# A change to a kernel

A Trainium2 kernel in raw Bass. Each change is traced through the code before it is run; then its result is given, and at the end why.

## The inputs

From the reference program:

~~~python
D_MODEL = 1024
BATCH = 1
SEQ = 1024
DEPTH = 1
CTX_LEN = 256
GRID_W = 64
ROPE_BASE = 10000.0
NORM_EPS = 1e-6
DA_HEADS = 4
DA_QK_DIM = 64
DA_V_DIM = 2 * DA_QK_DIM
DA_WIDTH = DA_HEADS * DA_V_DIM
Q_BLOCK = 128
GLA_HEADS = 4
GLA_K_DIM = 64
GLA_V_DIM = 128
GLA_WIDTH = GLA_HEADS * GLA_V_DIM
GLA_GATE_RANK = 16
GLA_GATE_TAU = 16.0
GLA_CHUNK = 64
MIX_WIDTH = DA_WIDTH + GLA_WIDTH
IN_PROJ_SIZES = (DA_HEADS * 2 * DA_QK_DIM, DA_HEADS * 2 * DA_QK_DIM, DA_WIDTH,
                 GLA_HEADS * GLA_K_DIM, GLA_HEADS * GLA_K_DIM, GLA_WIDTH, GLA_WIDTH,
                 GLA_GATE_RANK, GLA_GATE_RANK)
IN_PROJ_DIM = sum(IN_PROJ_SIZES)
N_GROUPS = 4
EXPERTS_PER_GROUP = 8
N_EXPERTS = N_GROUPS * EXPERTS_PER_GROUP
TOP_K = 2
EXPERT_HIDDEN = 512
DISPATCH_BLOCK = 128
D_RNN = 1024
RNN_BLOCKS = 8
RNN_BLOCK_W = D_RNN // RNN_BLOCKS
CONV_W = 4
LRU_C = 8.0
N_HEADS = 8
QK_NOPE = 128
QK_ROPE = 64
QK_DIM = QK_NOPE + QK_ROPE
V_DIM = 128
Q_LORA = 256
KV_LORA = 256
def setup_inputs(seed=0):
    out = dict(first_inputs(seed))
    for name, value in second_inputs(seed + 1).items():
        if name != "x":
            out[name + "_2"] = value
    return out
def setup_inputs(seed=0):
    import zlib
    import numpy as np
    out = dict(_drawn_inputs(seed))
    spreads = {}
    factors = {'norm_mix_g': 3.309,
     'norm_ffn_g': 3.288,
     'da_lambda': 6.051,
     'da_subln_g': 3.209,
     'gla_gate_b': 2.945,
     'gla_norm_g': 5.729,
     'router_group_b': 8.0,
     'router_expert_b': 4.739,
     'lru_ba_2': 46.541,
     'lru_bx_2': 33.235,
     'q_norm_g_2': 4.217,
     'qk_norm_q_g_2': 3.609,
     'qk_norm_k_g_2': 4.458,
     'router_bg_2': 13.088,
     'router_be_2': 4.722}
    for name, (base, spread) in spreads.items():
        noise = np.random.default_rng([zlib.crc32(name.encode()), seed]).standard_normal(out[name].shape)
        drawn = base * np.exp(spread * noise) if base else spread * noise
        out[name] = jnp.asarray(drawn.astype(out[name].dtype))
    for name, factor in factors.items():
        out[name] = (out[name] * factor).astype(out[name].dtype)
    return out
~~~

## The kernel

This version passes the check below. Parts that the changes do not touch are left out, as marked.

~~~python
from contextlib import ExitStack
from itertools import accumulate
import numpy as np
import concourse.bass as bass
from concourse import mybir
P = 128
F32 = mybir.dt.float32
F32R = mybir.dt.float32r
I32 = mybir.dt.int32
U32 = mybir.dt.uint32
ALU = mybir.AluOpType
ACT = mybir.ActivationFunctionType
AX_X = mybir.AxisListType.X
BANK = 512
D = 1024
KD = D // P
T = 1024
TT = T // P
# ... lines 19 to 21 left out
        self.eng, self.sem, self.n, self.base = eng, sem, 0, 0
    def mark(self, ins):
        ins.then_inc(self.sem, 1)
        self.n += 1
    def settle(self):
        self.eng.wait_ge(self.sem, self.base + self.n)
    def link(self, ins):
        self.mark(ins)
        self.settle()
# ... lines 31 to 34 left out
        self.nc, self.ctx, self.stage_sems = nc, ctx, []
        self.first, self.early = ExitStack(), ExitStack()
    def sem(self, name):
        s = self.nc.alloc_semaphore(name)
        self.stage_sems.append(s)
        return s
# ... lines 41 to 44 left out
    def keep(self, name, shape, dt=F32):
        return self.ctx.enter_context(self.nc.sbuf_tensor(name, shape, dt))
# ... lines 47 to 52 left out
    core.ident = core.keep("ident", [P, P])
    core.eps = core.keep("eps", [P, 1])
    core.ones = core.keep("ones", [P, P])
    core.chunk_incl = core.keep("chunk_incl", [P, P])
    core.chunk_suffix = core.keep("chunk_suffix", [P, P])
    core.before = core.keep("before", [P, P])
    core.causal = core.keep("causal", [P, P])
def column_rows(inp):
    rows = lambda a: a.rearrange("(n p) -> n p", p=P)
    first = [("b_ada", rows(inp["b_ada"][0])[0:2 * KD]), ("norm_mix_g", rows(inp["norm_mix_g"][0])),
             ("c", rows(inp["c"][0])), ("c_ctx", rows(inp["c_ctx"]))]
# ... lines 64 to 103 left out
    turned = core.sem("open_turned")
    half_a, half_v = core.sem("open_half_a"), core.sem("open_half_v")
# ... lines 106 to 118 left out
        sb = lambda name, shape: ctx.enter_context(nc.sbuf_tensor("open_" + name, shape, F32))
        slab = sb("slab", [P, KD, RUN])
        xt = sb("xt", [P, n, D])
        ht = sb("ht", [P, 2, KD, P])
# ... lines 123 to 125 left out
        st = sb("st", [P, n, 4])
        ps = ctx.enter_context(nc.psum_tensor("open_ps", [P, BANKS, BANK], F32))
        ps_c = ctx.enter_context(nc.psum_tensor("open_ps_c", [P, BANK], F32))
# ... lines 129 to 185 left out
                def turn_rows_of(j):
                    total = rows_at[j][1].shape[1]
                    pe.wait_ge(v_loaded[j], 16 * len(rows_at[j][0]))
                    nc.tensor.transpose(ps_v[:, j, 0:total], flat[j][0:total, :], core.ident[0:total, 0:total]) \
                        .then_inc(v_turned, 1)
# ... lines 191 to 249 left out
                def root(i):
                    act.wait_ge(squared, i + 1)
                    nc.scalar.activation(st[:, i, 1:2], st[:, i, 0:1], ACT.Sqrt, scale=1.0 / D,
                                         bias=core.eps[:]).then_inc(root_ready, 1)
# ... lines 254 to 285 left out
                def normalise(i):
                    dve.wait_ge(root_ready, i + 1)
                    ch.link(V.reciprocal(st[:, i, 2:3], st[:, i, 1:2]))
                    V.tensor_scalar(xt[:, i], xt[:, i], st[:, i, 2:3], None, ALU.mult).then_inc(xn_ready, 1)
# ... lines 290 to 347 left out
def pair(core, ctx, name, shape, side="left"):
# ... lines 349 to 357 left out
def keep_running(core, dst, count):
    for _ in range(count):
        core.nc.tensor.matmul(dst, core.ident[:], core.ones[:], start=True, stop=True)
# ... lines 361 to 364 left out
        last = nc.tensor.matmul(dst, a_high, b_high, start=False, stop=(k == len(terms) - 1))
# ... lines 366 to 368 left out
def linear(core, name, h, kc, tokens, w, out, features_first, n_slabs, tail=0, S=512):
# ... lines 370 to 394 left out
        ps = ctx.enter_context(nc.psum_tensor(f"{name}_ps", [P, BUF, BANK], F32))
# ... lines 396 to 541 left out
    S, BUF, PARTS = BANK, 4, 4
# ... lines 543 to 566 left out
    turned, placed = core.sem("inproj_turned"), core.sem("inproj_placed")
# ... lines 568 to 573 left out
        sb = lambda n, sh: ctx.enter_context(nc.sbuf_tensor(f"inproj_{n}", sh, F32))
# ... lines 575 to 580 left out
        ps = ctx.enter_context(nc.psum_tensor("inproj_ps", [P, BUF, BANK], F32))
        ps_r = ctx.enter_context(nc.psum_tensor("inproj_ps_r", [P, BANK], F32))
        ps_t = ctx.enter_context(nc.psum_tensor("inproj_ps_t", [P, 2, BANK], F32))
# ... lines 584 to 756 left out
    core.v1, core.at1 = place_columns(core, "v1", tables[0])
    core.v2, core.at2 = place_columns(core, "v2", tables[1])
    core.mods = core.keep_early("mods", [P, 2, 2 * KD])
    core.mix_scale = core.keep_early("mix_scale", [P, 2, KD])
    core.cond = core.keep_early("cond", [P, KD, LANE])
    core.pick_wide = core.keep_early("pick_wide", [P, P])
    with ExitStack() as ctx:
        n_ctx = inp["ctx"].shape[1] // P
        hT = pair(core, ctx, "h1T", [P, KD, (n_ctx + TT) * P], side="right")
        shift = [core.mods[:, j, 0:KD] for j in range(2)]
        tiles = [(inp["ctx"][0, i * P:(i + 1) * P, :], core.mix_scale[:, 1], shift[1]) for i in range(n_ctx)]
# ... lines 768 to 774 left out
def diff_attention(core, inp, proj, qT, kT, mix, beyond_rows, early):
# ... lines 776 to 781 left out
    with ExitStack() as ctx:
        sb = lambda n, s, d=F32: ctx.enter_context(nc.sbuf_tensor("da_" + n, s, d))
# ... lines 784 to 790 left out
        small_in = core.sem("da_small_in")
# ... lines 792 to 808 left out
        G = len(GROUPS)
        assert G == 3
        TURN_LAG, WEIGH_LAG = 2, 3
        with ExitStack() as c2:
            s2 = lambda n, s, d=F32: c2.enter_context(nc.sbuf_tensor("da_" + n, s, d))
# ... lines 814 to 993 left out
def turn_normed(core, name, o, sums, g, mix):
    nc = core.nc
    H = o.shape[2]
    high, low = mix
    rooted, own = core.sem(f"{name}_rooted"), core.sem(f"{name}_dve")
    scaled, turned = core.sem(f"{name}_scaled"), core.sem(f"{name}_turned")
    high_done, low_done = core.sem(f"{name}_high_done"), core.sem(f"{name}_low_done")
    with ExitStack() as ctx:
        ps = ctx.enter_context(nc.psum_tensor(f"{name}_ps", [P, 3, BANK], F32))
# ... lines 1003 to 1051 left out
        sb = lambda n, s: ctx.enter_context(core.nc.sbuf_tensor("gla_" + n, s, F32, side="right"))
        HK = GLA_H * GLA_K
        self.inp, self.proj, self.low_rank = inp, proj, low_rank
# ... lines 1055 to 1059 left out
        self.small_in = core.sem("gla_small_in")
# ... lines 1061 to 1076 left out
def gated_linear_attention(core, inp, proj, low_rank, mod_rows, right, early, close_early):
# ... lines 1078 to 1083 left out
    with ExitStack() as ctx:
        sb = lambda n, s, d=F32: ctx.enter_context(nc.sbuf_tensor("gla_" + n, s, d))
# ... lines 1086 to 1090 left out
        g = sb("gain", [P, 1])
        gr = sb("gr", [P, TT, HV])
        x_in, small_in = early.x_in, early.small_in
# ... lines 1094 to 1123 left out
        with ExitStack() as c2:
            s2 = lambda n, s, d=F32: c2.enter_context(nc.sbuf_tensor("gla_" + n, s, d))
# ... lines 1126 to 1371 left out
        turned = core.sem("gla_turned")
# ... lines 1373 to 1380 left out
        with ExitStack() as c2:
            s2 = lambda n, s, d=F32: c2.enter_context(nc.sbuf_tensor("gla_" + n, s, d))
# ... lines 1383 to 1386 left out
            ps_c = c2.enter_context(nc.psum_tensor("gla_ps_c", [P, 2, 2, 2, P], F32))
            ps_o = c2.enter_context(nc.psum_tensor("gla_ps_o", [P, 2, 2, BANK], F32))
            ps_t = c2.enter_context(nc.psum_tensor("gla_ps_t", [P, 2, BANK], F32))
# ... lines 1390 to 1392 left out
            with nc.Block(no_gpsimd_drain=True) as block:
                @block.tensor
                def _(pe):
# ... lines 1396 to 1427 left out
                    def turn(n):
# ... lines 1429 to 1488 left out
                def _(act):
                    nc.scalar.activation(gr[:], gr[:], ACT.Silu).then_inc(silu_done, 1)
                    def root(n):
                        act.wait_ge(o_done, n + 1)
                        if n >= 1:
                            act.wait_ge(squared, n * GLA_H)
                        for h in range(GLA_H):
                            nc.scalar.activation(junk[:, h], head(n, h), ACT.Square, accum_out=st[:, n, 0, h:h + 1]).then_inc(squared, 1)
                        act.wait_ge(squared, (n + 1) * GLA_H)
                        nc.scalar.activation(st[:, n, 1], st[:, n, 0], ACT.Sqrt, scale=1.0 / GLA_V, bias=core.eps[:]) \
                            .then_inc(rooted, 1)
                    def take_high(n):
                        act.wait_ge(turned, n + 1)
# ... lines 1502 to 1519 left out
    def __init__(self, core, ctx, name, G, rt, side="left"):
        sb = lambda n, s, d=F32: ctx.enter_context(core.nc.sbuf_tensor(f"{name}_{n}", s, d, side=side))
        self.G, self.E = G, rt.E
        self.lg = sb("lg", [P, TT, G + rt.E])
# ... lines 1524 to 1526 left out
        self.first, self.beyond = sb("first", [P, rt.E]), sb("beyond", [P, rt.E])
        self.gp = sb("gp", [P, TT, 8])
# ... lines 1529 to 1535 left out
        self.both = sb("both", [P, TT, rt.E])
        self.earlier = sb("earlier", [P, TT + 1, rt.E])
# ... lines 1538 to 1549 left out
class SplitWeights:
    RB, EACH = 3, 2
    def __init__(self, core, name, w):
        self.core, self.name = core, name
# ... lines 1554 to 1558 left out
    def place_raw(self, ctx, side="left"):
        self.raw = ctx.enter_context(self.core.nc.sbuf_tensor(f"{self.name}_raw", [P, self.RB, D], F32, side=side))
    def place(self, ctx, upto, side="left"):
# ... lines 1562 to 1571 left out
        self.core.nc.scalar.copy(self.high[k // self.EACH][:, k % self.EACH], self.raw[:, k % self.RB]).then_inc(self.high_done, 1)
    def split_low(self, dve, k):
# ... lines 1574 to 1580 stand in the diff
    XB, HB = 3, 2
    x_in = [core.sem(f"{name}_x_in{b}") for b in range(XB)]
    small_in = core.sem(f"{name}_small_in")
    gain_in = core.sem(f"{name}_gain_in")
    late_in = core.sem(f"{name}_late_in")
    w_split = weights.split
    done = core.sem(f"{name}_done")
# ... lines 1588 to 1595 stand in the diff
    stored = [core.sem(f"{name}_stored{b}") for b in range(XB)]
    h_stored = [core.sem(f"{name}_h_stored{b}") for b in range(HB)]
    high, low = hT
    with ExitStack() as ctx:
        sb = lambda n, s, d=F32: ctx.enter_context(nc.sbuf_tensor(f"{name}_{n}", s, d))
        if weights.raw is None:
            weights.place_raw(ctx)
        weights.place(ctx, KD)
        raw, w_h, w_l = weights.raw, Joined(weights.high, weights.EACH), Joined(weights.low, weights.EACH)
        xt, yt, ht = sb("x", [P, XB, D]), sb("y", [P, XB, D]), sb("h", [P, HB, D])
# ... lines 1606 to 1611 stand in the diff
            gain_vector, gain = gain[0], sb("gain", [P, D])[:]
        ps = ctx.enter_context(nc.psum_tensor(f"{name}_ps", [P, 2, 2 * BANK], F32))
        ps_t = ctx.enter_context(nc.psum_tensor(f"{name}_ps_t", [P, 2 * BANK], F32))
        ps_l = ctx.enter_context(nc.psum_tensor(f"{name}_ps_l", [P, 2, BANK], F32))
        halves = [slice(h * BANK, (h + 1) * BANK) for h in range(2)]
        with nc.Block(no_gpsimd_drain=True) as block:
            @block.sync
            def _(sp):
                for k in range(weights.asked, KD):
                    weights.load(sp, k)
                for i in range(XB):
                    sp.dma_start(xt[:, i], x[i * P:(i + 1) * P, :]).then_inc(x_in[i], 16)
                for tile, row in late:
# ... lines 1625 to 1634 stand in the diff
            @block.tensor
            def _(pe):
# ... lines 1637 to 1640 left out
                def product_part(i, h, k):
                    for n, (a, b) in enumerate(terms(i, h, k)):
# ... lines 1643 to 1665 stand in the diff
                    keep_running(core, ps[:, 0, 0:P], 14)
                for k in range(KD):
                    pe.wait_ge(w_split, k + 1)
                    for i in range(2):
                        for h in range(2):
# ... lines 1671 to 1694 stand in the diff
                    weights.split_high(act, k)
                def root(i):
                    act.wait_ge(added, i + 1)
                    if i >= 1:
                        act.wait_ge(summed, i)
                    nc.scalar.activation(sq, yt[:, i % XB], ACT.Square, accum_out=st[:, i, 0:1]).then_inc(summed, 1)
                    act.wait_ge(summed, i + 1)
                    nc.scalar.activation(st[:, i, 1:2], st[:, i, 0:1], ACT.Sqrt, scale=1.0 / D, bias=core.eps[:]) \
                        .then_inc(rooted, 1)
                def keep(i):
# ... lines 1705 to 1722 stand in the diff
                for k in range(weights.ready, KD):
                    weights.split_low(dve, k)
                ch = Chain(dve, own)
                wide = lambda a: a.rearrange("p (q k) -> p q k", k=KD)
                def add_up(i):
                    b = i % XB
                    dve.wait_ge(done, i + 1)
                    dve.wait_ge(x_in[b], 16 * (i // XB + 1))
# ... lines 1731 to 1736 stand in the diff
                        y = yt[:, b]
                    V.tensor_tensor(yt[:, b], y, xt[:, b], ALU.add).then_inc(added, 1)
                def normalise(i):
                    b = i % HB
                    dve.wait_ge(rooted, i + 1)
# ... lines 1742 to 1748 stand in the diff
                    scaled = V.scalar_tensor_tensor(h, wide(yt[:, i % XB]), st[:, i, 2:3], wide(gain), ALU.mult, ALU.mult)
                    if shift is None:
                        scaled.then_inc(h_ready, 1)
# ... lines 1752 to 1769 stand in the diff
                    ch.link(V.max(q.gm[:, i], q.gp[:, i]))
                    ch.link(V.max_index(q.gi[:, i], q.gm[:, i], q.gp[:, i]))
                    ch.link(V.tensor_copy(q.gif[:, i:i + 1], q.gi[:, i, 0:1]))
                    ch.link(V.tensor_scalar(q.gsel[:, i], q.idx[:, 0:G], q.gif[:, i:i + 1], None, ALU.is_equal))
                    dve.wait_ge(logits_read, i + 1)
                    ch.link(V.tensor_tensor(q.prod[:], lg[:, i, G:GE].rearrange("p (g e) -> p g e", e=EPG),
                                            q.gsel[:, i].unsqueeze(2).broadcast_to([P, G, EPG]), ALU.mult))
                    ch.link(V.reduce_sum(q.ein[:, i], q.prod[:].rearrange("p g e -> p e g"), AX_X))
                    ch.link(V.max(q.em[:, i], q.ein[:, i]))
                    ch.link(V.max_index(q.ei[:, i], q.em[:, i], q.ein[:, i]))
                    ch.link(V.tensor_copy(q.eif[:, i], q.ei[:, i, 0:2]))
                    ch.link(V.scalar_tensor_tensor(q.eif[:, i], q.gif[:, i:i + 1].broadcast_to([P, 2]), float(EPG), q.eif[:, i],
                                                   ALU.mult, ALU.add))
                    ch.link(V.tensor_tensor(q.picks[:, i], q.idx[:, 0:q.E].unsqueeze(1).broadcast_to([P, 2, q.E]),
                                            q.eif[:, i].unsqueeze(2).broadcast_to([P, 2, q.E]), ALU.is_equal))
                    ch.link(V.tensor_tensor(q.both[:, i], q.picks[:, i, 0], q.picks[:, i, 1], ALU.add))
                    ch.link(V.tensor_tensor(q.earlier[:, i + 1], q.earlier[:, i], q.both[:, i], ALU.add))
# ... lines 1787 to 1812 stand in the diff
                choice.number(nc, rt).then_inc(numbered, 1)
                for i in range(TT):
                    b = i % XB
                    pool.wait_ge(added, i + 1)
                    pool.dma_start(out[i * P:(i + 1) * P, :], yt[:, b]).then_inc(stored[b], 16)
                    pool.wait_ge(h_ready, i + 1)
                    pool.dma_start(rows_out[i * P:(i + 1) * P, :], ht[:, i % HB]).then_inc(h_stored[i % HB], 16)
                for b in range(XB):
                    pool.wait_ge(stored[b], 16 * len(range(b, TT, XB)))
                for b in range(HB):
                    pool.wait_ge(h_stored[b], 16 * len(range(b, TT, HB)))
# ... lines 1824 to 1833 left out
        self.over = beyond_blocks(slots)
        self.steps = -(-(T - slots) // P)
# ... lines 1836 to 1843 left out
def route(core, name, choice, rt, weights):
# ... lines 1845 to 1847 left out
    G, lg = choice.G, choice.lg
# ... lines 1849 to 1854 left out
    with ExitStack() as ctx:
        sb = lambda n, s, d=F32: ctx.enter_context(nc.sbuf_tensor(f"{name}_{n}", s, d))
        idx, tok, own_row, thr = choice.idx, choice.tok, choice.own_row, choice.thr
        first, beyond = choice.first, choice.beyond
        gm, em = choice.gm, choice.em
        picks, both, earlier = choice.picks, choice.both, choice.earlier
        absent, tokf = sb("absent", [P, NB]), sb("tokf", [P, NB])
        gx = sb("gx", [P, TT, G])
# ... lines 1863 to 1876 left out
        bcmp = sb("bcmp", [1, OVER, E])
        bef = sb("bef", [1, OVER])
# ... lines 1879 to 1884 stand in the diff
                weights.load_first(sp)
            @block.gpsimd
# ... lines 1887 to 1889 left out
            def _(pe):
                flat = lambda a: a.rearrange("p t e -> p (t e)")
                nc.tensor.matmul(flat(ps_r[:]), core.before[:], flat(both[:]), start=True, stop=False)
# ... lines 1893 to 1898 stand in the diff
                    last = nc.tensor.matmul(ps_t[:, 0:NE], hot_s[:, n, :], hot_b[:, n, :], start=(n == 0),
# ... lines 1900 to 1908 left out
            def _(dve):
                ch = Chain(dve, own)
                V = nc.vector
                wide = lambda a, n: a.unsqueeze(2).broadcast_to([P, TT, n])
                wide2 = lambda a: a.unsqueeze(2).broadcast_to([P, TT // 2, 2 * NE])
                V.tensor_tensor(gx[:], lg[:, :, 0:G], wide(gm[:, :, 0], G), ALU.subtract).then_inc(shifted, 1)
# ... lines 1915 to 2000 left out
        last = {i % self.RAW: part for i, part in enumerate(self.order)}
# ... lines 2002 to 2046 left out
def expert_lanes(core, name, rt, xn_rows, weights, tables, F, gate, y_rows, ahead):
    nc = core.nc
    KF = F // P
# ... lines 2050 to 2053 left out
    sem = lambda n: core.sem(f"{name}_{n}")
# ... lines 2055 to 2057 left out
    gu_done, silu_done, h_ready = sem("gu_done"), sem("silu_done"), sem("h_ready")
# ... lines 2059 to 2064 left out
    over_h_ready, over_h_turned, over_hT_ready, over_y_done = (sem(f"over_{n}") for n in ("h_ready", "h_turned", "hT_ready", "y_done"))
# ... lines 2066 to 2069 left out
    with ExitStack() as ctx:
        sb = lambda n, s, d=F32: ctx.enter_context(nc.sbuf_tensor(f"{name}_{n}", s, d))
# ... lines 2072 to 2076 left out
        hT = sb("hT", [P, KF, P])
# ... lines 2078 to 2315 left out
def pairs_to_output(core, name, rt, xn_rows, weights, tables, F, y_rows, x_rows, out):
    nc = core.nc
    KF = F // P
# ... lines 2319 to 2331 left out
    h_ready = core.sem(f"{name}_h_ready")
# ... lines 2333 to 2341 left out
    over_h_ready, over_h_turned, over_hT_ready, over_y_done = (core.sem(f"{name}_over_{n}") for n in ("h_ready", "h_turned", "hT_ready", "y_done"))
# ... lines 2343 to 2349 left out
    with ExitStack() as ctx:
        sb = lambda n, s, d=F32: ctx.enter_context(nc.sbuf_tensor(f"{name}_{n}", s, d))
# ... lines 2352 to 2357 left out
        hT = sb("hT", [P, KF, P])
# ... lines 2359 to 2370 left out
        with nc.Block(no_gpsimd_drain=True) as block:
# ... lines 2372 to 2619 left out
            def _(dve):
# ... lines 2621 to 2633 left out
                def copy_h(half, par):
# ... lines 2635 to 2637 left out
                    nc.vector.tensor_copy(hT[:].rearrange("p k t -> p (k t)"), ps_h[:, 0:KF * P]).then_inc(hT_ready, 1)
# ... lines 2639 to 2644 left out
                for counter in (xT_ready[1], y_copied[1], h_ready, hT_ready):
                    dve.sem_inc(counter, 1)
# ... lines 2647 to 2667 left out
                def over_half(j):
# ... lines 2669 to 2676 left out
                    nc.vector.tensor_copy(hT[:].rearrange("p k t -> p (k t)"), ps_h[:, 0:KF * P]).then_inc(over_hT_ready, 1)
# ... lines 2678 to 2683 left out
                for i in range(TT):
                    for z, (added, rest) in enumerate(((first_added, xt[:, i]), (second_added, out_row(i)))):
# ... lines 2686 to 2688 left out
                        nc.vector.scalar_tensor_tensor(out_row(i), y_row(i, z), rt.weight[:, i, z:z + 1], rest, ALU.mult, ALU.add) \
                            .then_inc(added, 1)
def used_blocks(eng, rt):
    return eng.value_load(rt.used[0:1, 0:1], min_val=0, max_val=rt.over)
def in_groups(eng, rt, used, body):
    with eng.Fori(0, rt.over // BEYOND_EACH) as group:
# ... lines 2695 to 2697 left out
def ffn1(core, inp, mix, right, mod_rows, x1, xn, y, x3, s):
    nc = core.nc
    with ExitStack() as ctx:
        core.ctx_keep = lambda n, s, d: ctx.enter_context(nc.sbuf_tensor(n, s, d))
        rt = Routing(core, "rt1", inp["expert_w_gate"].shape[1], SLOTS1)
        router = [inp[n][0] for n in ("router_group_w", "router_expert_w", "router_group_b", "router_expert_b")]
        G = router[0].shape[1]
        F = inp["expert_w_gate"].shape[3]
        weights = [inp[n][0] for n in ("expert_w_gate", "expert_w_up", "expert_w_down")]
        with ExitStack() as c2:
            choice = Choice(core, c2, "pick1", G, rt)
            ctx_rows = ExitStack()
            ffn_rows = ctx_rows.enter_context(nc.sbuf_tensor("ffn_rows", [P, 2, D], F32))
# ... lines 2711 to 2717 stand in the diff
            ring = LaneWeights(core, c2, ctx_ahead, "exp1", rt.first_over, *weights)
            ahead = SumAhead(core, ring.lent, inp, x1, inp["w_in_2"][0][:, LATENT])
            route(core, "route1", choice, rt, ring)
            expert_lanes(core, "exp1", rt, xn, ring, weights, F, core.gate_rows[:, 1], y, ahead)
        with ExitStack() as c2:
            uT = pair(core, c2, "u1T", [P, KD, T])
            combine_norms(core, inp, rt, y, x1, core.gate_rows, x3, uT, ahead, s["c_rows"])
# ... lines 2725 to 2729 left out
class SumAhead:
    FIRST = 3
# ... lines 2732 to 2747 left out
def combine_norms(core, inp, rt, y_rows, x, r, out, uT, ahead, c_rows):
    nc = core.nc
    YB, XB, IB = 3, 3, ahead.FIRST
# ... lines 2751 to 2768 left out
    h_ready = core.sem("cn_h_ready")
    turned = core.sem("cn_turned")
    high_done = core.sem("cn_high_done")
    low_done = core.sem("cn_low_done")
    stored = [core.sem(f"cn_stored{b}") for b in range(XB)]
    high, low = uT
    with ExitStack() as ctx:
        sb = lambda n, s: ctx.enter_context(nc.sbuf_tensor(f"cn_{n}", s, F32))
# ... lines 2777 to 2779 left out
        xt, r, x3, h = ahead.xt, r, sb("x3", [P, XB, D]), sb("h", [P, 2, D])
        st = sb("st", [P, TT, 6])
        ps = ctx.enter_context(nc.psum_tensor("cn_ps", [P, 2, 2 * BANK], F32))
        ps_c = ctx.enter_context(nc.psum_tensor("cn_ps_c", [P, 2, 2, BANK], F32))
        with nc.Block(no_gpsimd_drain=True) as block:
# ... lines 2785 to 2814 left out
            def _(act):
# ... lines 2816 to 2831 left out
                def root(i, x, ready, at, summed, done):
                    act.wait_ge(ready, i + 1)
                    if i >= 2:
                        act.wait_ge(turned, i - 1)
                    nc.scalar.activation(h[:, i % 2], x, ACT.Square, accum_out=st[:, i, at:at + 1]) \
                        .then_inc(summed, 1)
                    act.wait_ge(summed, i + 1)
                    nc.scalar.activation(st[:, i, at + 1:at + 2], st[:, i, at:at + 1], ACT.Sqrt, scale=1.0 / D,
                                         bias=core.eps[:]).then_inc(done, 1)
# ... lines 2841 to 2869 left out
            def _(dve):
                ch = Chain(dve, own)
                V = nc.vector
                def add_up(i):
                    rr, w = r[:, i % 2], rt.weight
                    if i < IB:
                        dve.wait_ge(ahead.x_first, 16)
                    else:
                        dve.wait_ge(x_in[i % IB], 16 * (i // IB))
                    dve.wait_ge(y_in[i % YB], 32 * (i // YB + 1))
                    V.scalar_tensor_tensor(rr, y[i % YB][0][:], w[:, i, 0:1], xt[:, i % IB], ALU.mult, ALU.add).then_inc(first_added, 1)
                    dve.wait_ge(first_added, i + 1)
                    V.scalar_tensor_tensor(rr, y[i % YB][1][:], w[:, i, 1:2], rr, ALU.mult, ALU.add).then_inc(x2_ready, 1)
                def normalise(i):
                    dve.wait_ge(rooted, i + 1)
                    if i >= XB:
                        dve.wait_ge(stored[i % XB], 16 * (i // XB))
                    ch.link(V.reciprocal(st[:, i, 2:3], st[:, i, 1:2]))
                    V.scalar_tensor_tensor(x3[:, i % XB], r[:, i % 2], st[:, i, 2:3], g_final, ALU.mult, ALU.mult) \
                        .then_inc(x3_ready, 1)
# ... lines 2890 to 2930 left out
            def _(pe):
                def turn(i):
# ... lines 2933 to 2961 left out
def recurrent_branch(core, inp, uT, hg, gate_cols, gT):
# ... lines 2963 to 2990 left out
    with ExitStack() as ctx:
# ... lines 2992 to 3007 left out
        with nc.Block(no_gpsimd_drain=True) as block:
# ... lines 3009 to 3125 left out
            def _(dve):
# ... lines 3127 to 3155 left out
                for c in range(ALL):
                    if c + 1 < ALL:
                        split_slab(c + 1)
                    if c < KD:
# ... lines 3160 to 3164 left out
                        for j in range(1, CONV):
                            ins = V.scalar_tensor_tensor(xc[:, b], xp[b][:, j:j + T], tap(j), xc[:, b], ALU.mult, ALU.add)
# ... lines 3167 to 3189 left out
def mla_front(core, inp, c_rows, qnT, knT, qrT, krT, vt, rq):
    nc = core.nc
    H, C = MLA_H, 256
    SCALE = QK ** -0.5
# ... lines 3194 to 3500 left out
def mla_attention(core, name, qnT, knT, qrT, krT, v, rq, o_pair, next_slab):
    nc = core.nc
    LAG, HELD = 4, 4
    H = MLA_H
# ... lines 3505 to 3517 left out
    with ExitStack() as ctx:
# ... lines 3519 to 3527 left out
        with nc.Block(no_gpsimd_drain=True) as block:
# ... lines 3529 to 3596 left out
            def _(act):
                def exponential(n):
# ... lines 3599 to 3604 left out
                    nc.scalar.activation(p[:, b, 0:(qt + 1) * P], ps[:, n % 2, 0:(qt + 1) * P], ACT.Exp,
                                         bias=st[:, b, 1:2], scale=rq[:, qt, h:h + 1], accum_out=ls[:, b, 0:1]) \
# ... lines 3607 to 3678 left out
def merged_product(core, name, oT, first_slab, aT, gT, mT, next_weights):
# ... lines 3680 to 3686 left out
    done = core.sem(f"{name}_done")
    ga_done, gb_done = core.sem(f"{name}_ga_done"), core.sem(f"{name}_gb_done")
    a_gated, b_gated = core.sem(f"{name}_a_gated"), core.sem(f"{name}_b_gated")
    added = core.sem(f"{name}_added")
    high_done, merged = core.sem(f"{name}_high_done"), core.sem(f"{name}_merged")
    o_h, o_l = oT
    with ExitStack() as ctx:
# ... lines 3694 to 3699 left out
        with nc.Block(no_gpsimd_drain=True) as block:
# ... lines 3701 to 3743 left out
            def _(act):
                def split(c):
                    act.wait_ge(w_in, 16 * (c + 1))
                    if c >= BUF:
                        act.wait_ge(done, c - BUF + 1)
# ... lines 3749 to 3756 left out
                for c in range(KD):
                    if c + 1 < KD:
                        gates(c + 1)
                    act.wait_ge(added, c + 1)
                    nc.scalar.copy(mT[0][:, c], a[:, c % BUF]).then_inc(high_done, 1)
# ... lines 3762 to 3773 left out
            def _(dve):
# ... lines 3775 to 3779 left out
                for c in range(KD):
                    b = c % BUF
                    dve.wait_ge(gb_done, c + 1)
                    dve.wait_ge(done, c + 1)
# ... lines 3784 to 3786 left out
                    V.tensor_tensor(a[:, b], a[:, b], gb[:, b], ALU.add).then_inc(added, 1)
                    dve.wait_ge(high_done, c + 1)
                    low_part(nc, mT[1][:, c], a[:, b], mT[0][:, c]).then_inc(merged, 1)
# ... lines 3790 to 3798 left out
def mixer2(core, inp, x3, s, x4, xn, router, new_choice, rt):
    nc = core.nc
    with ExitStack() as ctx:
# ... lines 3802 to 3814 left out
        mT = pair(core, ctx, "mergedT", [P, KD, T])
        weights = SplitWeights(core, "out2", inp["w_out_2"][0])
        weights.place_raw(ctx)
        weights.place(ctx, 2)
# ... lines 3819 to 3825 stand in the diff
    nc = core.nc
    with ExitStack() as ctx:
        core.ctx_keep = lambda n, s, d: ctx.enter_context(nc.sbuf_tensor(n, s, d))
        rt = Routing(core, "rt2", inp["exp_w1_2"].shape[1], P // 2)
        router = [inp[n][0] for n in ("router_wg_2", "router_we_2", "router_bg_2", "router_be_2")]
        G = router[0].shape[1]
        F = inp["exp_w1_2"].shape[3]
        weights = [inp[n][0] for n in ("exp_w1_2", "exp_w3_2", "exp_w2_2")]
        with ExitStack() as c2:
            choice = mixer2(core, inp, x3, s, x4, xn, router, lambda: Choice(core, c2, "pick2", G, rt, "right"), rt)
            pairs = PairWeights(core, c2, "exp2", *weights)
            route(core, "route2", choice, rt, pairs)
            pairs_to_output(core, "exp2", rt, xn, pairs, weights, F, y, x4, out)
# ... lines 3839 to 3847 left out
def program(nc, inp, out):
# ... lines 3849 to 3851 left out
    with ExitStack() as ctx:
# ... lines 3853 to 3855 left out
        mod_rows = scratch("mod_rows", (4, D))
# ... lines 3857 to 3872 left out
        x1, x3, x4 = (scratch(f"x{i}", (T, D)) for i in (1, 3, 4))
# ... lines 3874 to 3896 left out
~~~

## The check

Each version is built for the chip and then run in the instruction-level simulator with its race detector on. The run must end, and the outputs must be finite and agree with the reference within bounds. A version can fail by a data race, a semaphore race, a deadlock, NaN or inf, wrong values, a read of memory that it has not written, or a refusal by the build. The simulator fills memory that was never written with NaN and refuses most reads of bytes that still belong to an earlier tile.

## Change 1, to the kernel above

~~~diff
--- before.py
+++ after.py
@@ -1574,7 +1574,7 @@
         dve.wait_ge(self.high_done, k + 1)
         high, low = (t[k // self.EACH][:, k % self.EACH] for t in (self.high, self.low))
         low_part(self.core.nc, low, self.raw[:, k % self.RB], high).then_inc(self.split, 1)
-def residual_norm(core, name, hT, weights, x, gate, out, gain, shift, rows_out, router, choice, rt, late=()):
+def residual_norm(core, name, hT, weights, x, gate, out, gain, shift, columns, rows_out, router, choice, rt, late=()):
     nc = core.nc
     wg, we, bg, be = router
     G, GE = wg.shape[1], wg.shape[1] + we.shape[1]
@@ -1588,8 +1588,10 @@
     own = core.sem(f"{name}_dve")
     added = core.sem(f"{name}_added")
     summed, rooted = core.sem(f"{name}_summed"), core.sem(f"{name}_rooted")
-    h_ready, turned = core.sem(f"{name}_h_ready"), core.sem(f"{name}_turned")
-    half_a, half_v = core.sem(f"{name}_half_a"), core.sem(f"{name}_half_v")
+    h_ready, turned, kept = core.sem(f"{name}_h_ready"), core.sem(f"{name}_turned"), core.sem(f"{name}_kept")
+    columns_in, wr_scaled = core.sem(f"{name}_columns_in"), core.sem(f"{name}_wr_scaled")
+    shift_weighed, shift_done = core.sem(f"{name}_shift_weighed"), core.sem(f"{name}_shift_done")
+    shift_taken = core.sem(f"{name}_shift_taken")
     logits_done, logits_read = core.sem(f"{name}_logits_done"), core.sem(f"{name}_logits_read")
     numbered = core.sem(f"{name}_numbered")
     lg = choice.lg
@@ -1606,6 +1608,8 @@
         sq, turn = raw[:, 0], raw[:, 1:3].rearrange("p b (k t) -> p b k t", t=P)
         st = sb("st", [P, TT, 3])
         wr, bias = sb("wr", [P, KD, GE]), sb("bias", [P, GE])
+        wr_gain, column = sb("wr_gain", [P, KD, GE]), sb("column", [P, len(columns), KD])
+        of_shift = sb("of_shift", [P, GE])
         if isinstance(gain, bass.AP):
             gain_vector = None
         else:
@@ -1625,10 +1629,13 @@
                     sp.dma_start(tile, row.partition_broadcast(P)).then_inc(late_in, 16)
                 if gain_vector is not None:
                     sp.dma_start(gain, gain_vector.partition_broadcast(P)).then_inc(gain_in, 16)
-                sp.dma_start(wr[:, :, 0:G], wg.rearrange("(p k) n -> p k n", p=P)).then_inc(small_in, 16)
-                sp.dma_start(wr[:, :, G:GE], we.rearrange("(p k) n -> p k n", p=P)).then_inc(small_in, 16)
+                sp.dma_start(wr[:, :, 0:G], wg.rearrange("(k p) n -> p k n", p=P)).then_inc(small_in, 16)
+                sp.dma_start(wr[:, :, G:GE], we.rearrange("(k p) n -> p k n", p=P)).then_inc(small_in, 16)
                 sp.dma_start(bias[:, 0:G], bg.partition_broadcast(P)).then_inc(small_in, 16)
                 sp.dma_start(bias[:, G:GE], be.partition_broadcast(P)).then_inc(small_in, 16)
+                for c, vector in enumerate(columns):
+                    sp.dma_start(column[:, c], vector.rearrange("(k p) -> p k", p=P),
+                                 allow_slow_non_contiguous=True).then_inc(columns_in, 16)
                 for i in range(XB, TT):
                     sp.wait_ge(added, i - XB + 1)
                     sp.dma_start(xt[:, i % XB], x[i * P:(i + 1) * P, :]).then_inc(x_in[i % XB], 16)
@@ -1643,23 +1650,25 @@
                         last = nc.tensor.matmul(ps[:, i % 2, halves[h]], a, b, start=(k == 0 and n == 0),
                                                 stop=(k == KD - 1 and n == 2))
                     return last
+                steps = [(h, k) for h in range(2) for k in range(KD)]
+                def product_steps(i, first, behind):
+                    for h, k in steps[first:behind]:
+                        last = product_part(i, h, k)
+                    if behind == len(steps):
+                        last.then_inc(done, 1)
                 def turn_rows_of(i):
-                    pe.wait_ge(h_ready, i + 1)
+                    pe.wait_ge(added, i + 1)
                     if i >= 1:
-                        pe.wait_ge(half_a, i)
-                        pe.wait_ge(half_v, i)
+                        pe.wait_ge(kept, i)
                     for k in range(KD):
-                        last = nc.tensor.transpose(ps_t[:, k * P:(k + 1) * P], ht[:, i % HB, k * P:(k + 1) * P], core.ident[:])
+                        last = nc.tensor.transpose(ps_t[:, k * P:(k + 1) * P], yt[:, i % XB, k * P:(k + 1) * P], core.ident[:])
                     last.then_inc(turned, 1)
                 def logits(i):
-                    pe.wait_ge(half_a, i + 1)
-                    pe.wait_ge(half_v, i + 1)
-                    if i == 0:
-                        pe.wait_ge(small_in, 64)
+                    pe.wait_ge(kept, i + 1)
                     if i >= 2:
                         pe.wait_ge(logits_read, i - 1)
                     for k in range(KD):
-                        last = nc.tensor.matmul(ps_l[:, i % 2, 0:GE], turn[:, i % 2, k, :], wr[:, k, :],
+                        last = nc.tensor.matmul(ps_l[:, i % 2, 0:GE], turn[:, i % 2, k, :], wr_gain[:, k, :],
                                                 start=(k == 0), stop=(k == KD - 1))
                     last.then_inc(logits_done, 1)
                 if weights.ready == 0:
@@ -1671,24 +1680,37 @@
                             last = product_part(i, h, k)
                         if k == KD - 1:
                             last.then_inc(done, 1)
+                pe.wait_ge(wr_scaled, 1)
+                if shift is not None:
+                    pe.wait_ge(shift_weighed, 1)
+                    nc.tensor.matmul(ps_l[:, 1, 0:GE], core.ones[:], of_shift[:], start=True, stop=True).then_inc(shift_done, 1)
                 for i in range(2, TT):
                     pe.wait_ge(added, i - 1)
-                    for k in range(KD):
-                        product_part(i, 0, k)
+                    if i == 2:
+                        product_steps(i, 0, 6)
+                        turn_rows_of(0)
+                        product_steps(i, 6, 10)
+                        if shift is not None:
+                            pe.wait_ge(shift_taken, 1)
+                        logits(0)
+                        product_steps(i, 10, 14)
+                        turn_rows_of(1)
+                        product_steps(i, 14, 16)
+                        continue
                     if i == 3:
-                        turn_rows_of(1)
-                        logits(0)
-                    if i == 4:
+                        product_steps(i, 0, 2)
                         logits(1)
-                    if i >= 4:
-                        logits(i - 2)
-                    for k in range(KD):
-                        last = product_part(i, 1, k)
-                    last.then_inc(done, 1)
-                    turn_rows_of(0 if i == 2 else i - 1)
-                logits(TT - 2)
+                    product_steps(i, 2 if i == 3 else 0, 6)
+                    turn_rows_of(i - 1)
+                    product_steps(i, 6, 10)
+                    logits(i - 1)
+                    product_steps(i, 10, 16)
+                pe.wait_ge(added, TT - 1)
+                keep_running(core, ps[:, 0, 0:P], 8 if gate is not None else 3)
                 turn_rows_of(TT - 1)
+                keep_running(core, ps[:, 0, 0:P], 4)
                 logits(TT - 1)
+                keep_running(core, ps[:, 0, 0:P], 12)
             @block.scalar
             def _(act):
                 for k in range(weights.ready, KD):
@@ -1705,18 +1727,16 @@
                     act.wait_ge(turned, i + 1)
                     if i >= 2:
                         act.wait_ge(logits_done, i - 1)
-                    nc.scalar.copy(turn[:, i % 2, 0:4].rearrange("p k t -> p (k t)"), ps_t[:, 0:BANK]).then_inc(half_a, 1)
+                    nc.scalar.copy(turn[:, i % 2].rearrange("p k t -> p (k t)"), ps_t[:]).then_inc(kept, 1)
                 act.wait_ge(w_split, KD)
-                for i in range(TT):
-                    if i == 2:
-                        keep(0)
-                    if i == 3:
-                        keep(1)
-                    if i >= 3:
-                        keep(i - 1)
+                root(0)
+                root(1)
+                keep(0)
+                keep(1)
+                for i in range(2, TT):
                     root(i)
-                keep(TT - 1)
-                act.wait_ge(half_a, TT)
+                    keep(i)
+                act.wait_ge(kept, TT)
             @block.vector
             def _(dve):
                 V = nc.vector
@@ -1731,6 +1751,7 @@
                     if i >= XB:
                         dve.wait_ge(stored[b], 16 * (i // XB))
                         dve.wait_ge(h_ready, i - XB + 1)
+                        dve.wait_ge(turned, i - XB + 1)
                     y = ps[:, i % 2]
                     if gate is not None:
                         ch.link(V.tensor_tensor(yt[:, b], y, gate, ALU.mult))
@@ -1742,7 +1763,6 @@
                     if i == 0 and gain_vector is not None:
                         dve.wait_ge(gain_in, 16)
                     if i >= HB:
-                        dve.wait_ge(turned, i - HB + 1)
                         dve.wait_ge(h_stored[b], 16 * (i // HB))
                     ch.link(V.reciprocal(st[:, i, 2:3], st[:, i, 1:2]))
                     h = feature_major(ht[:, b])
@@ -1752,18 +1772,27 @@
                     else:
                         ch.link(scaled)
                         V.tensor_tensor(h, h, wide(shift), ALU.add).then_inc(h_ready, 1)
-                def keep(i):
-                    dve.wait_ge(turned, i + 1)
-                    if i >= 2:
-                        dve.wait_ge(logits_done, i - 1)
-                    V.tensor_copy(turn[:, i % 2, 4:].rearrange("p k t -> p (k t)"), ps_t[:, BANK:]).then_inc(half_v, 1)
+                def weigh_columns():
+                    dve.wait_ge(small_in, 64)
+                    dve.wait_ge(columns_in, 16 * len(columns))
+                    over = lambda c: column[:, c].unsqueeze(2).broadcast_to([P, KD, GE])
+                    ch.link(V.tensor_tensor(wr_gain[:], wr[:], over(0), ALU.mult))
+                    if shift is not None:
+                        ch.link(V.tensor_tensor(wr[:], wr[:], over(1), ALU.mult))
+                        V.reduce_sum(of_shift[:], wr[:].rearrange("p k e -> p e k"), AX_X).then_inc(shift_weighed, 1)
+                    dve.sem_inc(wr_scaled, 1)
+                def take_shift():
+                    dve.wait_ge(shift_done, 1)
+                    V.tensor_tensor(bias[:], ps_l[:, 1, 0:GE], bias[:], ALU.add).then_inc(shift_taken, 1)
+                    dve.wait_ge(shift_taken, 1)
                 def read(i):
                     dve.wait_ge(logits_done, i + 1)
                     if i == 0:
-                        dve.wait_ge(small_in, 64)
                         dve.wait_ge(numbered, 1)
-                    ch.mark(V.tensor_tensor(choice.gp[:, i, 0:G], ps_l[:, i % 2, 0:G], bias[:, 0:G], ALU.add))
-                    V.tensor_tensor(lg[:, i], ps_l[:, i % 2, 0:GE], bias[:], ALU.add).then_inc(logits_read, 1)
+                    ch.mark(V.scalar_tensor_tensor(choice.gp[:, i, 0:G], ps_l[:, i % 2, 0:G], st[:, i, 2:3], bias[:, 0:G],
+                                                   ALU.mult, ALU.add))
+                    V.scalar_tensor_tensor(lg[:, i], ps_l[:, i % 2, 0:GE], st[:, i, 2:3], bias[:], ALU.mult, ALU.add) \
+                        .then_inc(logits_read, 1)
                 def choose(i):
                     q = choice
                     ch.settle()
@@ -1787,26 +1816,24 @@
                 if late:
                     dve.wait_ge(late_in, 16 * len(late))
                 dve.wait_ge(w_split, KD)
-                for i in range(TT):
-                    if i == 3:
-                        keep(1)
-                    if i >= 3:
-                        for j in {3: (0,), 4: (1, 2)}.get(i, (i - 2,)):
-                            read(j)
-                            choose(j)
+                weigh_columns()
+                add_up(0)
+                add_up(1)
+                if shift is not None:
+                    take_shift()
+                normalise(0)
+                normalise(1)
+                read(0)
+                choose(0)
+                for i in range(2, TT):
                     add_up(i)
                     if i == 2:
-                        keep(0)
-                    if i >= 3:
-                        keep(i - 1)
+                        read(1)
+                        choose(1)
                     normalise(i)
-                read(TT - 2)
-                keep(TT - 1)
-                choose(TT - 2)
-                read(TT - 1)
-                choose(TT - 1)
+                    read(i)
+                    choose(i)
                 dve.wait_ge(logits_read, TT)
-                dve.wait_ge(half_v, TT)
                 ch.settle()
             @block.gpsimd
             def _(pool):
@@ -1879,6 +1906,7 @@
         ps_r = ctx.enter_context(nc.psum_tensor(f"{name}_ps_r", [P, TT, E], F32))
         ps_c = ctx.enter_context(nc.psum_tensor(f"{name}_ps_c", [P, BANK], F32))
         ps_t = ctx.enter_context(nc.psum_tensor(f"{name}_ps_t", [P, BANK], F32))
+        ps_f = ctx.enter_context(nc.psum_tensor(f"{name}_ps_f", [P, BANK], F32))
         with nc.Block(no_gpsimd_drain=True) as block:
             @block.sync
             def _(sp):
@@ -1893,6 +1921,7 @@
                 nc.tensor.matmul(flat(ps_r[:]), core.ones[:], flat(earlier[:, 0:TT]), start=False, stop=True)
                 last = nc.tensor.matmul(ps_c[:, 0:E], core.ones[:], earlier[:, TT], start=True, stop=True)
                 last.then_inc(ranks_done, 1)
+                keep_running(core, ps_f[:, 0:P], 24)
                 for n in range(2 * TT):
                     if n % TT == 0:
                         pe.wait_ge(hot_ready, n // TT + 1)
@@ -2711,7 +2740,7 @@
             late = [(core.gate_rows[:, 0], mod_rows[0]), (core.gate_rows[:, 1], mod_rows[1]),
                     (ffn_rows[:, 1], mod_rows[2]), (ffn_rows[:, 0], mod_rows[3])]
             residual_norm(core, "outproj", mix, SplitWeights(core, "outproj", inp["w_out"][0]), inp["x"][0], core.gate_rows[:, 0], x1,
-                          ffn_rows[:, 0], ffn_rows[:, 1], xn, router, choice, rt, late=late)
+                          ffn_rows[:, 0], ffn_rows[:, 1], (mod_rows[3], mod_rows[2]), xn, router, choice, rt, late=late)
             ctx_rows.close()
             right.close()
             ctx_ahead = ExitStack()
@@ -3819,7 +3848,7 @@
         merged_product(core, "mout", o_pair, first_slab, s["aT"], s["gT"], mT, weights)
         raw.close()
         choice = new_choice()
-        residual_norm(core, "out2", mT, weights, x3, None, x4, [inp["norm2_g_2"][0]], None, xn, router, choice, rt)
+        residual_norm(core, "out2", mT, weights, x3, None, x4, [inp["norm2_g_2"][0]], None, (inp["norm2_g_2"][0],), xn, router, choice, rt)
     core.end_stage()
     return choice
 def second_block(core, inp, x3, s, x4, xn, y, out):
~~~

### Trace

1. Hunks in order.
- Signature: new argument `columns`.
- Semaphores: `half_a`, `half_v` go. `kept`, `columns_in`, `wr_scaled`, `shift_weighed`, `shift_done`, `shift_taken` come.
- SBUF: `wr_gain` [P, KD, GE] ([P,8,36] in the `outproj` call), `column`, `of_shift`.
- SP: `wr` is loaded as "(k p)", and `column` by strided DMAs.
- PE: `turn_rows_of` reads `yt` after `added` and `kept`. `logits` uses `wr_gain`.
- PE order: a shift matmul into `ps_l[:, 1]`, interleaved steps, `keep_running` into `ps[:, 0, 0:P]`.
- ACT: `keep` copies both banks of `ps_t`; new order.
- DVE: `add_up` gains a `turned` wait, and `normalise` loses one. `keep` goes, with its waits. `weigh_columns` and `take_shift` come, and `read` scales by `st[:, i, 2:3]`.
- DVE order rewritten.
- `route`: `ps_f` and a `keep_running`.
- Two callers pass `columns`.

2. Is the arithmetic preserved? The logits are h·W + bias with h = y·r·gain + shift, which equals r·(y·(gain∘W)) + shift·W + bias. The transpose of `yt[:, b, k*P:(k+1)*P]` puts feature k·128+p on partition p, matching "(k p)" for both `wr` and `column`. The old "(p k)" fitted the permuted `ht`. In `late`, `ffn_rows[:, 0]` (gain) comes from `mod_rows[3]` and the shift from `mod_rows[2]`, so `columns` = (gain, shift) is in the right order. `ones` against `of_shift` sums over partitions after `reduce_sum` summed over k. The formula holds.

3. Space and legality. The residual_norm PSUM is unchanged at 4+2+2 = 8 banks. `route` has `ps_r` at 8·32·4 = 1 KiB, then `ps_c`, `ps_t` and `ps_f`: four banks at most. In the `outproj` call SBUF grows by 1152 + 64 + 144 = 1360 bytes a partition; the total cannot be formed from the printed lines. `nc.scalar.copy(..., ps_t[:])` reads 1024 fp32 across two banks. The Trainium skill, "Advanced Engine Details and Errata", states that trn2 lets one instruction read several banks. The new `scalar_tensor_tensor` has one PSUM tensor input. The strided `column` load carries `allow_slow_non_contiguous=True`.

4. `weigh_columns`. `wr_gain` is written under `ch.link`, which waits for completion, so `dve.sem_inc(wr_scaled, 1)` follows finished data. PE does `pe.wait_ge(wr_scaled, 1)` before any `logits`. The in-place scaling of `wr` follows the linked read. `of_shift` carries its own `shift_weighed` increment on the instruction, and PE waits on it. `small_in` is awaited at 64 of 64 and `columns_in` at its full count. The `small_in` waits dropped from `logits` and `read` are covered here.

5. `ps_l[:, 1]` and `bias`. The shift matmul raises `shift_done`; `take_shift` waits for it, writes `bias`, then `dve.wait_ge(shift_taken, 1)` fences `read(0)`. `logits(1)` rewrites that bank at i = 3, after `pe.wait_ge(shift_taken, 1)` at i = 2. For i ≥ 2, `logits_read ≥ i-1` frees slot i % 2. `read` marks the `gp` instruction on `own` and increments `logits_read` from the next DVE instruction reading the same bank, as in the earlier form, and the DVE queue is strict FIFO.

6. Does the schedule cycle? PE order after products 0 and 1:
- i=2: wait `added ≥ 1`, P2[0:6], turn0, P2[6:10], logits0, P2[10:14], turn1, P2[14:16], `done` = 3.
- i=3: wait `added ≥ 2`, P3[0:2], logits1, P3[2:6], turn2, P3[6:10], logits2, P3[10:16].

ACT runs root0, root1, keep0, keep1, root2, keep2. DVE runs add0, add1, take_shift, norm0, norm1, read0, choose0, add2, read1, choose1, norm2, read2, choose2, add3.
- turn0 needs `added ≥ 1`. keep0 follows root1, which needs add1, which needs only `done` = 2 from PE.
- logits0 and turn1 need `kept ≥ 1`, met by keep0.
- add2 needs `done` = 3, reached without DVE beyond add1 and take_shift.
- turn2 needs `added ≥ 3` and `kept ≥ 2`. keep2 needs root2, `turned ≥ 3` and `logits_done ≥ 1`.
- norm2 needs `h_stored[0] ≥ 16`; Pool issues that after `h_ready ≥ 1`.
- read2 needs logits2, which needs keep2 and `logits_read ≥ 1`.

At i=5, PE waits `added ≥ 4`, and turn4 needs `added ≥ 5`. add4 needs `done` = 5, raised at the end of i=4, and follows read3, whose logits3 lies inside i=4. At i=7, turn6, logits6 and `done` = 8 come, then turn7 needs `added ≥ 8`; add7 follows read6. Every wait has an earlier producer.

7. Counts. `done` = 2 + 6 = 8, since each i ends with `behind` = 16; the empty-range case never arises. `turned`: 0, 1, then 2..6, then 7, eight in all. `logits_done`: 0, 1, 2..6, 7. `kept` reaches 8 = TT, and `logits_read` reaches 8.

8. `yt` has a new reader on PE. add_up(3) overwrites slot 0 after `turned ≥ 1`, `stored[0] ≥ 16` and `h_ready ≥ 1`; add_up(7) overwrites slot 1 after `turned ≥ 5`, which covers turn4. `h_ready` implies `rooted`, so the Square read is done. PE no longer reads `ht`, so the `turned` wait dropped from `normalise` guarded nothing that remains.

9. `ps_t` and `turn`. turn(i) waits `kept ≥ i`, and keep(i) waits `turned ≥ i+1`; only ACT reads `ps_t` now. keep(i) writes `turn[:, i % 2]` after `logits_done ≥ i-1`. `turn` aliases `raw[:, 1:3]`, and ACT writes all of it after `act.wait_ge(w_split, KD)`. `sq` is `raw[:, 0]`, disjoint from it.

10. `st[:, i, 2:3]` in `read(i)`. It is written by the linked reciprocal of `normalise(i)`, which precedes `read(i)` for every i: norm1 before read1, norm2 before read2. The stale pointer-scalar hazard described in the Trainium skill, "VectorE: DVE Perf Modes", is removed by that semaphore wait.

11. The tail `keep_running` into `ps[:, 0, 0:P]`. Slot 0 last held product 6, read by add_up(6). `pe.wait_ge(added, TT - 1)` is `added ≥ 7`, raised by add_up(6); with a gate, the PSUM read is the linked multiply before it. add_up(7) reads slot 1, banks 2 and 3, while the filler writes bank 0. In product order h=0 then h=1, the interleaved turns and logits write other banks, so no written-bits are cleared mid-group. The final 12 matmuls carry no increment; the body of `end_stage` is left out. `ps_f` has no reader; whether it overlaps an earlier block's bank is decided in the same place as for `ps_r`, `ps_c` and `ps_t`.

12. Weighing. No cycle, count mismatch or unordered access appears in the printed lines. The riskiest new access is the filler matmul into `ps[:, 0, 0:P]`, closed by `pe.wait_ge(added, TT - 1)`, followed by PE's read of `yt`, closed by `dve.wait_ge(turned, i - XB + 1)`. Residual risks are SBUF space, the unmarked trailing matmuls and rounding that flips a near-tied expert choice. The forecast is a pass.

Verdict before the run: it passes the check (chance of passing: 77 in 100).

### Result

The version passed the check. It also gave the right result on a Trainium2 chip.

## Why change 1 passed

A near version failed with a data race:

~~~text
PsumBankConflict: PSUM bank conflict (core 0): DVE READ(route1_ps_c) and the earlier PE WRITE(route1_ps_c) both use PSUM bank 1, partitions 0-31, and nothing orders them: the earlier instruction is PE instruction #3671 and engine DVE is only synchronized with PE instructions through #3661.
Prior Instruction I-7930 :  PE Matmult out=[dt.float32@route1_ps_c_set+128:[[512, 128], [1, 128]]] in=[dt.float32@ones_set:[[128, 128], [1, 128]], dt.float32@ident_set:[[128, 128], [1, 128]]] start_tensor_calc=True stop_tensor_calc=True tile_size=(128, 128) tile_position=(0, 0) 
[cut]
~~~

From that version to this one:

~~~diff
--- before.py
+++ after.py
@@ -1907,4 +1907,5 @@
         ps_c = ctx.enter_context(nc.psum_tensor(f"{name}_ps_c", [P, BANK], F32))
         ps_t = ctx.enter_context(nc.psum_tensor(f"{name}_ps_t", [P, BANK], F32))
+        ps_f = ctx.enter_context(nc.psum_tensor(f"{name}_ps_f", [P, BANK], F32))
         with nc.Block(no_gpsimd_drain=True) as block:
             @block.sync
@@ -1921,5 +1922,5 @@
                 last = nc.tensor.matmul(ps_c[:, 0:E], core.ones[:], earlier[:, TT], start=True, stop=True)
                 last.then_inc(ranks_done, 1)
-                keep_running(core, ps_c[:, P:2 * P], 24)
+                keep_running(core, ps_f[:, 0:P], 24)
                 for n in range(2 * TT):
                     if n % TT == 0:
~~~

The most exposed addition is the filler in `route`. It is issued right after `last.then_inc(ranks_done, 1)` and carries no increment, so that semaphore covers none of its 24 matmuls.

The near version aimed it at `ps_c[:, P:2 * P]`. `ps_c` is `[P, BANK]`, one bank, and its columns `0:E` hold a result that DVE reads (likely after `ranks_done`; those lines are left out). The message names this pair: DVE READ of `route1_ps_c` against PE write I-7930, at offset 128 with operands `ones` and `ident`. DVE is synchronized through #3661 and the write is #3671, ten instructions later; its offset, its 128 columns and its operands are those of the filler.

The deciding rule is in the message and in the Trainium skill, "PSUM — Partial Sum Buffer": two engines on one bank and quadrant collide even at disjoint columns, so the guard goes by bank, not by address. No chip run of the near version is shown; the page says such a collision gives status 1004 and wrong reads.

This version writes `keep_running(core, ps_f[:, 0:P], 24)` into a full bank of its own, which the printed lines give no reader. In `residual_norm` the tail filler on bank 0 is held by `pe.wait_ge(added, TT - 1)`, and add_up(7) reads slot 1.

The trace in hindsight. Step 11 decided it: the tail filler closed by `added ≥ 7`, and "`ps_f` has no reader". It did not state that a separate bank, rather than separate columns, is the protection, and step 12 did not rank the `route` filler as riskiest.



Step 3's SBUF total rested on left-out lines, as did step 11's remark on `end_stage`. Step 2's remark on the permuted `ht` rested on `feature_major`, whose body is left out. The pass settles space, the two-bank copy, the unmarked trailing matmuls and the near-tie rounding for these inputs, and the chip run agrees.

To carry over. When filler matmuls without an increment are added after a semaphore-carrying matmul, check which PSUM bank they write: free columns in a bank and quadrant that another engine reads on that semaphore still collide, so aim them at a bank that no other engine accesses, or let a wait order them against that engine's access.
